# A change to a kernel

A Trainium2 kernel in raw Bass. Each change is traced through the code before it is run; then its result is given, and at the end why.

## The inputs

From the reference program:

~~~python
D_MODEL = 1024
BATCH = 1
SEQ = 256
DEPTH = 2
HEAD_DIM = 64
N_HEADS_SB = 8
N_HEADS_RET = 8
N_HEADS_SWA = 16
N_KV_SWA = 4
WINDOW = 128
Q_BLOCK = 128
RET_CHUNK = 128
ROPE_THETA = 10000.0
N_GROUPS = 4
EXPERTS_PER_GROUP = 8
N_EXPERTS = N_GROUPS * EXPERTS_PER_GROUP
TOP_K_IN_GROUP = 2
D_EXPERT = 512
MOE_BLOCK = 256
EPS = 1e-6
W_SB = N_HEADS_SB * HEAD_DIM
W_RET = N_HEADS_RET * HEAD_DIM
IN_AB = 3 * W_SB + 4 * W_RET
OUT_AB = W_SB + W_RET
W_Q_SWA = N_HEADS_SWA * HEAD_DIM
W_KV_SWA = N_KV_SWA * HEAD_DIM
IN_C = W_Q_SWA + 2 * W_KV_SWA
N_EVEN = (DEPTH + 1) // 2
N_ODD = DEPTH // 2
kernel_name = 'hybrid_sb_retnet_swa_hmoe'
_drawn_inputs = setup_inputs
def setup_inputs(seed: int = 0) -> dict:
    key = jax.random.key(seed)
    ks = jax.random.split(key, 20)
    f32 = jnp.float32
    nrm = lambda k, shape, fan_in: jax.random.normal(k, shape, f32) * (fan_in ** -0.5)
    return {
        'x': jax.random.normal(ks[0], (BATCH, SEQ, D_MODEL), f32),
        'attn_norm_g': 1.0 + 0.02 * jax.random.normal(ks[1], (DEPTH, D_MODEL), f32),
        'ffn_norm_g': 1.0 + 0.02 * jax.random.normal(ks[2], (DEPTH, D_MODEL), f32),
        'w_in_ab': nrm(ks[3], (N_EVEN, D_MODEL, IN_AB), D_MODEL),
        'w_out_ab': nrm(ks[4], (N_EVEN, OUT_AB, D_MODEL), OUT_AB),
        'ret_gn_g': 1.0 + 0.02 * jax.random.normal(ks[5], (N_EVEN, W_RET), f32),
        'w_in_c': nrm(ks[6], (N_ODD, D_MODEL, IN_C), D_MODEL),
        'b_in_c': 0.02 * jax.random.normal(ks[7], (N_ODD, IN_C), f32),
        'sinks': 0.5 * jax.random.normal(ks[8], (N_ODD, N_HEADS_SWA), f32),
        'w_out_c': nrm(ks[9], (N_ODD, W_Q_SWA, D_MODEL), W_Q_SWA),
        'b_out_c': 0.02 * jax.random.normal(ks[10], (N_ODD, D_MODEL), f32),
        'w_group': nrm(ks[11], (DEPTH, D_MODEL, N_GROUPS), D_MODEL),
        'w_expert_router': nrm(ks[12], (DEPTH, D_MODEL, N_EXPERTS), D_MODEL),
        'w_gate': nrm(ks[13], (DEPTH, N_EXPERTS, D_MODEL, D_EXPERT), D_MODEL),
        'w_up': nrm(ks[14], (DEPTH, N_EXPERTS, D_MODEL, D_EXPERT), D_MODEL),
        'w_down': nrm(ks[15], (DEPTH, N_EXPERTS, D_EXPERT, D_MODEL), D_EXPERT),
        'final_norm_g': 1.0 + 0.02 * jax.random.normal(ks[16], (D_MODEL,), f32),
    }
def setup_inputs(seed=0):
    import zlib
    import numpy as np
    out = dict(_drawn_inputs(seed))
    spreads = {}
    factors = {'sinks': 4.896, 'final_norm_g': 2.864}
    for name, (base, spread) in spreads.items():
        noise = np.random.default_rng([zlib.crc32(name.encode()), seed]).standard_normal(out[name].shape)
        drawn = base * np.exp(spread * noise) if base else spread * noise
        out[name] = __import__('jax').numpy.asarray(drawn.astype(out[name].dtype))
    for name, factor in factors.items():
        out[name] = (out[name] * factor).astype(out[name].dtype)
    return out
~~~

## The kernel

This version passes the check below. Parts that the changes do not touch are left out, as marked.

~~~python
from contextlib import ExitStack
import numpy as np
import concourse.bass as bass
from concourse import mybir
F32 = mybir.dt.float32
I32 = mybir.dt.int32
ALU = mybir.AluOpType
ACT = mybir.ActivationFunctionType
AX_X = mybir.AxisListType.X
P = 128
D = 1024
S = 256
NB = S // P
KD = D // P
HD = 64
HALF = 512
DEPTH = 2
SB_HEADS = 8
SB_GROUPS = SB_HEADS // 2
RET_HEADS = 8
TRI = 384
AB_IN = 7
AB_UNITS = AB_IN + 2
SWA_HEADS = 16
KV_HEADS = 4
C_IN = 3
C_UNITS = C_IN + 2
EXPERTS = 32
GROUPS = 4
PER_GROUP = EXPERTS // GROUPS
DE = 512
MH = DE // P
CAP = 64
PASSES = S // CAP
PAIRS = EXPERTS // 2
ROUTER = GROUPS + EXPERTS
RING = 6
# ... lines 38 to 46 stand in the diff
    inv = f32(10000.0) ** (-np.arange(0, HD, 2, dtype=f32) / f32(HD))
    ang = np.arange(S, dtype=f32)[:, None] * inv[None, :]
# ... lines 49 to 69 stand in the diff
            return ctx.enter_context(nc.semaphore(name))
        ring = sb("ring", [P, RING, UNIT])
        h = sb("h", [P, NB, D])
# ... lines 73 to 87 stand in the diff
        gate_all = sb("gate_all", [P, NB, PASSES * EXPERTS])
        tmp = sb("tmp", [P, 800])
        rounds = sb("rounds", [1, DEPTH, 2], I32)
        arena = sb("arena", [P, 16800])
        pos = [0]
        def carve(*shape, at=None):
            n = int(np.prod(shape))
            lo = pos[0] if at is None else at
            if at is None:
                pos[0] += n
            assert lo + n <= 16800
            v = arena[:, lo:lo + n]
# ... lines 100 to 104 left out
        sb_qT, sb_kT, sb_v = carve(SB_GROUPS, S), carve(SB_GROUPS, S), carve(NB, HALF)
        sb_w = carve(4, TRI)
        r_q, r_k, r_v, r_gate = (carve(NB, HALF) for _ in range(4))
        rope_a, rope_b = carve(NB, HALF), carve(NB, HALF)
        r_w = carve(2, TRI)
        catT = carve(KD, S)
        decay = carve(RET_HEADS, S)
# ... lines 112 to 115 left out
        c_q, c_k, c_v = carve(NB, D), carve(NB, KV_HEADS * 2 * HD), carve(NB, KV_HEADS * HD)
        c_in, c_a, c_b = carve(NB, HALF), carve(NB, HALF), carve(NB, HALF)
        c_kT = carve(KV_HEADS, S)
        c_s, c_p, c_pT = carve(2, TRI), carve(2, TRI), carve(2, TRI)
        c_o = carve(NB, D)
        c_min, c_sum, c_den = (carve(SWA_HEADS, NB) for _ in range(3))
        c_bin, c_bout = carve(C_IN * HALF), carve(D)
        c_qT = hnT
        attT = carve(KD, S, at=0)
        pos[0] = 0
        pick, pick_w = carve(NB, P), carve(NB, P)
        xeT = carve(KD, P)
        e_silu, e_h, e_hT = carve(DE), carve(DE), carve(MH, P)
        e_y = carve(D)
        pick_wT = carve(S)
        final_gain = carve(D, at=15700)
        spent = [0]
        def small(*shape):
            n = int(np.prod(shape))
# ... lines 135 to 141 left out
        logits = small(NB, ROUTER)
        g_max, g_sum, g_prob, g_best = (small(NB) for _ in range(4))
        g_less, g_exp, g_score, g_hot = (small(NB, GROUPS) for _ in range(4))
        e_all = small(NB, GROUPS, PER_GROUP)
        e_log, e_less, e_score, e_hot1, e_rest, e_hot2 = (small(NB, PER_GROUP) for _ in range(6))
        e_max, e_best, e_max2, e_ratio, e_den, gate1, gate2 = (small(NB) for _ in range(7))
        e_gate1, e_gate2, e_gates, e_both = (small(NB, PER_GROUP) for _ in range(4))
        chosen, gates, rank = (small(NB, GROUPS, PER_GROUP) for _ in range(3))
        fullest, fullest_all = small(1), small(1)
# ... lines 151 to 170 stand in the diff
        rooted = sem("rooted")
        rms_done = sem("rms_done")
        turned = sem("turned")
        normed = sem("normed")
        h_done = sem("h_done")
        out_ready = sem("out_ready")
        out_done = sem("out_done")
        ab = {n: sem("ab_" + n) for n in (
            "used", "act_evac", "rope_mul", "roped", "z", "log1p", "softplus", "cum", "expw",
            "weights", "av", "cat", "rq_turned", "rk_turned", "rq", "rk", "inner", "decayed", "ret_o",
            "gn", "gn_var", "gn_root", "gn_turned", "gn_cat", "out")}
        ab_landed = [sem(f"ab_landed{i}") for i in range(RING)]
        cc = {n: sem("c_" + n) for n in (
            "used", "biased", "rope_swap", "roped", "k_turned", "k", "q_turned", "q", "scores", "masked",
            "prob", "sink", "sink_exp", "p_turned", "pT", "o", "o_norm", "o_turned", "att_act", "att_dve",
            "out", "bias_h")}
        c_landed = [sem(f"c_landed{i}") for i in range(C_UNITS)]
        moe = []
        for l in range(DEPTH):
            m = {n: sem(f"m{l}_{n}") for n in (
                "logits", "group_less", "group_exp", "second", "second_exp", "chosen", "ranked", "fullest",
                "fullest_row", "rounds", "gathered", "xe", "silu", "hidden", "h_turned", "hT",
                "pickT", "pickT_sb", "y_low", "y_high", "pick", "pick_w", "used", "combined")}
            m["landed"] = [sem(f"m{l}_landed{i}") for i in range(RING)]
            moe.append(m)
        x_v = x[0].rearrange("(b p) d -> p b d", p=P)
        out_v = out[0].rearrange("(b p) d -> p b d", p=P)
        w_ab_v = w_in_ab[0].rearrange("(p k) n -> p k n", k=KD)
        w_c_v = w_in_c[0].rearrange("(p k) n -> p k n", k=KD)
        wo_ab_v = w_out_ab[0].rearrange("(u c p) n -> u p c n", u=2, p=P)
        wo_c_v = w_out_c[0].rearrange("(u c p) n -> u p c n", u=2, p=P)
        C_COLS = [2 * HALF, 0, HALF]
        OUT_BANKS = [0, 1, 6, 7]
        def slot_in(s):
# ... lines 205 to 210 stand in the diff
            return bass.AP(v.tensor, v.offset, [[0, P], [1, n]])
        def per_head(v, heads):
            return v.rearrange("p (h a c) -> p h a c", h=heads, a=2)
        def swapped(v, heads):
            ps, pn = v.ap[0]
            return bass.AP(v.tensor, v.offset + HD // 2, [[ps, pn], [HD, heads], [-HD // 2, 2], [1, HD // 2]])
        def over_heads(v, heads):
            ps, pn = v.ap[0]
            return bass.AP(v.tensor, v.offset, [[ps, pn], [0, heads], [HD // 2, 2], [1, HD // 2]])
        def spread(v, n):
            return v.unsqueeze(len(v.shape)).broadcast_to([*v.shape, n])
# ... lines 222 to 227 left out
        def of_pair(t, i):
            return spread(t[:, :, bass.ds(2 * i, 2)], CAP)
        before2 = before.unsqueeze(1).broadcast_to([P, 2, P])
        def head_rows(t, head, chunk=None):
            off = (head % 2) * HD
            return t[off:off + HD, head // 2 if chunk is None else chunk, :]
        block = ctx.enter_context(nc.Block())
        @block.sync
        def _(sp):
            def expert_unit(l, e, kind):
                one = bass.ds(e, 1)
# ... lines 239 to 251 stand in the diff
                    for j in range(RING):
# ... lines 253 to 261 stand in the diff
                    sp.wait_ge(ab["used"], u - RING + 1)
                if u < AB_IN:
                    sp.dma_start(slot_in(s), w_ab_v[:, :, u * HALF:(u + 1) * HALF]).then_inc(ab_landed[s], 16)
# ... lines 265 to 281 stand in the diff
                sp.dma_start(out_v[:, b, :], hr[:, b].rearrange("p k c -> p (k c)")).then_inc(out_done, 16)
            sp.wait_ge(out_done, 16 * NB)
        @block.gpsimd
        def _(pool):
            steps = [0]
# ... lines 287 to 300 left out
            for v, dst in enumerate((r_q, r_k)):
                pool.wait_ge(ab["rope_mul"], v + 1)
                pool.tensor_tensor(flat(dst), flat(rope_a), flat(rope_b), ALU.add).then_inc(ab["roped"], 1)
            def experts(l):
                m = moe[l]
                def weighted(i):
                    pool.tensor_tensor(pair_rows(pick_w), pair_rows(pick), of_pair(gate_all, i),
                                       ALU.mult).then_inc(m["pick_w"], 1)
# ... lines 309 to 317 left out
            link(pool.tensor_scalar(flat(gn_rstd), flat(gn_sum), HD * EPS, None, ALU.add))
            pool.tensor_tensor(flat(gn_rstd), flat(gn_rstd), minus_half[:], ALU.pow).then_inc(ab["gn_root"], 1)
# ... lines 320 to 322 left out
            for u in range(C_IN):
                heads = SB_HEADS if u else KV_HEADS
                pool.wait_ge(cc["biased"], u + 1)
                if u:
                    pool.wait_ge(cc["roped"], u)
                for b in range(NB):
                    op = pool.tensor_tensor(per_head(c_b[:, b, 0:heads * HD], heads),
# ... lines 330 to 336 stand in the diff
            inverse_rms(3)
            experts(1)
            inverse_rms(4)
        @block.scalar
        def _(act):
            steps = [0]
            def link(op):
                steps[0] += 1
# ... lines 345 to 370 stand in the diff
                    op = act.activation(dst[j], bank[2 * (u % 2) + j][:], func, scale=scale)
                op.then_inc(ab["act_evac"], 1)
            def chunks(t):
                return [flat(t[:, 2 * j:2 * j + 2, :]) for j in range(2)]
            def blocks(t):
                return [t[:, b, :] for b in range(NB)]
            def log1p(g):
                act.wait_ge(ab["z"], g + 1)
                for s in range(2):
                    t = sb_w[:, 2 * (g % 2) + s, :]
                    link(act.activation(t, bank[4 + 2 * (g % 2) + s][:, 0:TRI], ACT.Abs))
                    link(act.activation(t, t, ACT.Exp, scale=-1.0))
                    act.activation(t, t, ACT.Ln, bias=1.0).then_inc(ab["log1p"], 1)
            def stick_weights(g):
                act.wait_ge(ab["cum"], g + 1)
                for s in range(2):
                    act.activation(sb_w[:, 2 * (g % 2) + s, :], bank[4 + 2 * (g % 2) + s][:, 0:TRI],
                                   ACT.Exp).then_inc(ab["expw"], 1)
            evac(0, chunks(sb_qT), ACT.Copy, HD ** -0.5)
# ... lines 390 to 402 left out
            for j in range(2):
                op = act.activation(flat(r_kT[:, 2 * j:2 * j + 2, :]), bank[4 + j][:], ACT.Copy)
            op.then_inc(ab["rk"], 1)
            def experts(l):
                m = moe[l]
# ... lines 408 to 411 left out
                def silu(i, first=False):
                    act.wait_ge(m["used"], 3 * i + 1)
# ... lines 414 to 416 left out
                def copy_hidden(i):
                    act.wait_ge(m["h_turned"], i + 1)
                    act.activation(flat(e_hT), bank[6][:], ACT.Copy).then_inc(m["hT"], 1)
                def copy_last(i):
                    act.wait_ge(m["used"], 3 * i)
                    act.activation(e_y[:, HALF:D], bank[5][:], ACT.Copy).then_inc(m["y_high"], 1)
                    act.wait_ge(m["pickT"], i)
                    act.activation(pick_wT, bank[7][:, 0:S], ACT.Copy).then_inc(m["pickT_sb"], 1)
# ... lines 425 to 427 left out
                n = act.value_load(rounds[0:1, l, 0:1], min_val=PAIRS, max_val=PAIRS * PASSES)
                with act.Fori(1, n) as i:
                    copy_last(i)
                    silu(i)
# ... lines 432 to 437 stand in the diff
            experts(0)
            mean_squares(2)
            def turn_in(done, n, dst, banks, scale, signal):
                act.wait_ge(done, n)
                for j in range(2):
                    op = act.activation(flat(dst[:, 2 * j:2 * j + 2, :]), bank[banks[j]][:], ACT.Copy, scale=scale)
                op.then_inc(signal, 1)
            def prob(t):
# ... lines 446 to 448 left out
                for b, cols in enumerate((slice(0, P), slice(P, TRI))):
# ... lines 450 to 457 left out
            turn_in(cc["q_turned"], 1, c_qT[:, 0:4, :], (4, 5), -(HD ** -0.5), cc["q"])
            for t in range(SWA_HEADS):
                if t == 6:
                    turn_in(cc["q_turned"], 2, c_qT[:, 4:8, :], (2, 3), -(HD ** -0.5), cc["q"])
                prob(t)
            for b in range(NB):
                act.wait_ge(cc["o_turned"], 2 * b + 2)
                act.activation(attT[:, 4:8, b * P:(b + 1) * P], bank[3 + 2 * b][:].rearrange("p (c n) -> p c n", c=4),
# ... lines 466 to 470 left out
        def _(pe):
            def turn(dst, src):
                return pe.transpose(dst, src, ident)
            def turn_normed(n):
                if n == 0:
                    pe.wait_ge(early_in, 16)
# ... lines 477 to 483 left out
            def project(dst, unit):
                for b in range(NB):
                    for k in range(KD):
                        op = pe.matmul(dst[b][:], hnT[:, k, b * P:(b + 1) * P], unit[:, k, :],
                                       start=(k == 0), stop=(k == KD - 1))
                return op
            turn_normed(0)
            def in_proj(u):
                s = u % RING
                pe.wait_ge(ab_landed[s], 16 * (u // RING + 1))
# ... lines 494 to 506 left out
                op.then_inc(ab["used"], 1)
# ... lines 508 to 531 left out
            def stick_values(g):
# ... lines 533 to 535 left out
                for s in range(2):
                    head = 2 * g + s
                    t = sb_w[:, 2 * (g % 2) + s, :]
                    rows = slice(s * HD, (s + 1) * HD)
                    v = [sb_v[:, b, head * HD:(head + 1) * HD] for b in range(NB)]
                    lo, hi = (bank[4 + 2 * (g % 2) + b][rows, TRI:HALF] for b in range(NB))
# ... lines 542 to 585 left out
            def ret_values(head):
                pe.wait_ge(ab["decayed"], head + 1)
                t = r_w[:, head % 2, :]
                cols = slice(head * HD, (head + 1) * HD)
                pe.matmul(bank[4][:, cols], t[:, 0:P], r_v[:, 0, cols], start=True, stop=True)
                pe.matmul(bank[5][:, cols], t[:, P:S], r_v[:, 0, cols], start=True, stop=False)
                pe.matmul(bank[5][:, cols], t[:, S:TRI], r_v[:, 1, cols], start=False,
                          stop=True).then_inc(ab["ret_o"], 1)
            inner(0)
            for head in range(1, RET_HEADS):
                inner(head)
                ret_values(head - 1)
            ret_values(RET_HEADS - 1)
            def out_proj(t, c, b, half, unit):
                return pe.matmul(bank[OUT_BANKS[2 * b + half]][:], t[:, c, b * P:(b + 1) * P],
                                 unit[:, c % 4, half * HALF:(half + 1) * HALF], start=(c == 0), stop=(c == KD - 1))
# ... lines 602 to 604 left out
            for b in range(NB):
                for half in range(2):
                    for c in range(4):
                        op = out_proj(catT, c, b, half, slot_out(1))
            op.then_inc(ab["used"], 1)
# ... lines 610 to 615 left out
            pe.wait_ge(ab["gn_cat"], 1)
            for b in range(NB):
                for half in range(2):
                    for c in range(4, 8):
                        op = out_proj(catT, c, b, half, slot_out(2))
# ... lines 621 to 627 stand in the diff
                                       router[:, l, k, :], start=(k == 0), stop=(k == KD - 1))
                op.then_inc(m["logits"], 1)
                pe.wait_ge(m["chosen"], 1)
                one = [chosen[:, b].rearrange("p g e -> p (g e)") for b in range(NB)]
                pe.matmul(bank[1][:, 0:EXPERTS], before, one[0], start=True, stop=True)
                pe.matmul(bank[1][:, EXPERTS:2 * EXPERTS], before, one[1], start=True, stop=False)
                pe.matmul(bank[1][:, EXPERTS:2 * EXPERTS], ones[:], one[0], start=False,
                          stop=True).then_inc(m["ranked"], 1)
                def gather(i):
                    pe.wait_ge(m["pick"], i + 1)
                    for k in range(KD):
                        for b in range(NB):
                            op = pe.matmul(of_block(bank[4 + k // 4], k % 4), hr[:, b, k, :], pick[:, b, :],
                                           start=(b == 0), stop=(b == NB - 1))
                    op.then_inc(m["gathered"], 1)
# ... lines 643 to 649 stand in the diff
                            op = pe.matmul(dst[rows, :], lhsT[:, q, rows], unit[s][:, q, cols],
                                           start=(q == 0), stop=(q == steps - 1))
                    return op
                def turn_weights(i):
                    pe.wait_ge(m["pick_w"], i)
# ... lines 655 to 658 left out
                def combine(i, first=False, last=False):
# ... lines 660 to 662 left out
                    for b in range(NB):
                        for half in range(2):
                            op = pe.matmul(bank[2 * b + half][:], pick_wT[:, b * P:(b + 1) * P],
                                           e_y[:, half * HALF:(half + 1) * HALF], start=first, stop=last,
                                           skip_group_check=True)
                    if last:
                        op.then_inc(m["combined"], 1)
                def pair(i, first=False, second=False, final=False):
# ... lines 671 to 675 left out
                    both(i, 0, bank[6], xeT, KD, slice(0, DE)).then_inc(m["used"], 1)
                    if not first:
                        pe.wait_ge(m["pickT_sb"], i)
                    both(i, 1, bank[7], xeT, KD, slice(0, DE)).then_inc(m["used"], 1)
# ... lines 680 to 693 left out
                    both(i, 2, bank[4], e_hT, MH, slice(0, HALF))
                    both(i, 2, bank[5], e_hT, MH, slice(HALF, D)).then_inc(m["used"], 1)
                gather(0)
                pe.wait_ge(m["fullest"], 1)
                pe.transpose(bank[2][0:1, 0:P], fullest, ident).then_inc(m["fullest_row"], 1)
# ... lines 699 to 702 left out
                last = pe.value_load(rounds[0:1, l, 1:2], min_val=PAIRS - 1, max_val=PAIRS * PASSES - 1)
                with pe.Fori(2, last) as i:
                    pair(i)
                pair(last, final=True)
                turn_weights(n)
                combine(n, last=True)
            turn_normed(1)
            experts(0)
            turn_normed(2)
            for u in range(C_IN):
# ... lines 713 to 719 stand in the diff
                    op = turn(bank[6 + c // 2][:, (c % 2) * S + b * P:(c % 2) * S + (b + 1) * P],
                              c_k[:, b, c * P:(c + 1) * P])
            op.then_inc(cc["k_turned"], 1)
            def turn_q(j, banks):
                pe.wait_ge(cc["roped"], j + 2)
                for c in range(4):
                    for b in range(NB):
                        lo = (c % 2) * S + b * P
                        op = turn(bank[banks[c // 2]][:, lo:lo + P],
                                  c_q[:, b, j * HALF + c * P:j * HALF + (c + 1) * P])
                op.then_inc(cc["q_turned"], 1)
            turn_q(0, (4, 5))
            def swa_scores(t):
# ... lines 733 to 737 left out
                if t == SWA_HEADS // 2:
# ... lines 739 to 742 left out
                pe.matmul(dst[:, P:TRI], qT[:, P:S], kT, start=True, stop=True).then_inc(cc["scores"], 1)
# ... lines 744 to 750 left out
            def swa_values(t):
# ... lines 752 to 757 left out
                pT, dst, cols = c_pT[:, t % 2, :], bank[g % 2], slice(g * HD, (g + 1) * HD)
                lo, hi = (dst[:, b * S + (t % 4) * HD:b * S + (t % 4 + 1) * HD] for b in range(NB))
                pe.matmul(lo, pT[:, 0:P], c_v[:, 0, cols], start=True, stop=True)
                pe.matmul(hi, pT[:, P:S], c_v[:, 0, cols], start=True, stop=False)
                pe.matmul(hi, pT[:, S:TRI], c_v[:, 1, cols], start=False, stop=True).then_inc(cc["o"], 1)
            for t in range(SWA_HEADS + 3):
                if t < SWA_HEADS:
                    swa_scores(t)
                if 2 <= t < SWA_HEADS + 2:
# ... lines 767 to 772 left out
            for b in range(NB):
                for c in range(KD):
# ... lines 775 to 777 left out
            for part in range(2):
                pe.wait_ge(c_landed[C_IN + part], 16)
                if part == 0:
                    pe.wait_ge(cc["att_dve"], 2)
                else:
                    pe.wait_ge(cc["att_act"], 2)
# ... lines 784 to 790 stand in the diff
            turn_normed(3)
            experts(1)
        @block.vector
        def _(dve):
# ... lines 795 to 799 left out
            def norm(n):
                for b in range(NB):
                    dve.wait_ge(rooted, NB * n + b + 1)
                    if n < 2 * DEPTH:
                        dve.tensor_scalar(hr[:, b].rearrange("p k c -> p c k"),
                                          h[:, b, :].rearrange("p (c k) -> p c k", k=KD), rstd[:, n, b:b + 1], None,
                                          ALU.mult).then_inc(rms_done, 1)
                    else:
# ... lines 808 to 814 stand in the diff
                        dve.tensor_tensor(hnT[:, 4 * q:4 * q + 4, b * P:(b + 1) * P],
                                          bank[4 + 2 * b + q][:].rearrange("p (k c) -> p k c", k=4),
                                          spread(gains[:, n, 4 * q:4 * q + 4], P), ALU.mult).then_inc(normed, 1)
            norm(0)
            spread_normed(0)
            def softplus(g):
                for s in range(2):
                    t = sb_w[:, 2 * (g % 2) + s, :]
                    dve.wait_ge(ab["log1p"], 2 * g + s + 1)
                    link(dve.scalar_tensor_tensor(out=t, in0=bank[4 + 2 * (g % 2) + s][:, 0:TRI], scalar=0.0, in1=t,
                                                  op0=ALU.max, op1=ALU.add))
                    dve.tensor_tensor(diagonal(t), diagonal(t), before2, ALU.mult).then_inc(ab["softplus"], 1)
            def causal_weights(g):
                for s in range(2):
                    t = sb_w[:, 2 * (g % 2) + s, :]
                    dve.wait_ge(ab["expw"], 2 * g + s + 1)
                    dve.scalar_tensor_tensor(out=diagonal(t), in0=diagonal(t), scalar=3e38, in1=before2, op0=ALU.min,
                                             op1=ALU.mult).then_inc(ab["weights"], 1)
            def concat(g):
                dve.wait_ge(ab["av"], g + 1)
                for b in range(NB):
                    op = dve.tensor_copy(catT[:, g, b * P:(b + 1) * P], bank[4 + 2 * (g % 2) + b][:, TRI:HALF])
                op.then_inc(ab["cat"], 1)
            def rotate(v):
                dve.wait_ge(ab["used"], 4 + v)
                if v:
                    dve.wait_ge(ab["roped"], v)
                for b in range(NB):
                    src = bank[2 * ((3 + v) % 2) + b][:]
                    dve.tensor_tensor(per_head(rope_a[:, b, :], 8), per_head(src, 8), over_heads(cos[:, b, :], 8), ALU.mult)
                    op = dve.tensor_tensor(per_head(rope_b[:, b, :], 8), swapped(src, 8), over_heads(sin[:, b, :], 8),
                                           ALU.mult)
# ... lines 847 to 857 left out
            softplus(3)
            concat(2)
            causal_weights(3)
            dve.wait_ge(ab["rq_turned"], 1)
            for j in range(2):
# ... lines 863 to 869 stand in the diff
                    dve.wait_ge(ab["ret_o"], head - 1)
                dve.tensor_tensor(r_w[:, head % 2, 0:S], bank[2 + head % 2][:, 0:S], decay[:, head, :], ALU.mult)
                dve.tensor_tensor(r_w[:, head % 2, S:TRI], bank[2 + head % 2][:, S:TRI], decay[:, head, 0:P],
                                  ALU.mult).then_inc(ab["decayed"], 1)
            dve.wait_ge(ab["ret_o"], RET_HEADS)
            by_head = [bank[4 + b][:].rearrange("p (h e) -> p h e", e=HD) for b in range(NB)]
            heads_of = [t.rearrange("p b (h e) -> p (b h) e", e=HD) for t in (r_c, r_sq)]
# ... lines 877 to 880 left out
            for b in range(NB):
                op = dve.scalar_tensor_tensor(out=r_c[:, b].rearrange("p (h e) -> p h e", e=HD), in0=spread(gn_sum[:, b], HD),
                                              scalar=-1.0 / HD, in1=by_head[b], op0=ALU.mult, op1=ALU.add)
            link(op)
            link(dve.tensor_tensor(flat(r_sq), flat(r_c), flat(r_c), ALU.mult))
            dve.tensor_reduce(sums, heads_of[1], AX_X, ALU.add).then_inc(ab["gn_var"], 1)
            dve.wait_ge(ab["gn_root"], 1)
            link(dve.scalar_tensor_tensor(out=heads_of[0], in0=heads_of[0], scalar=HD ** 0.5, in1=spread(rs, HD),
                                          op0=ALU.mult, op1=ALU.mult))
            dve.wait_ge(ab["act_evac"], 5)
            dve.tensor_tensor(flat(r_c), flat(r_c), flat(r_gate), ALU.mult).then_inc(ab["gn"], 1)
# ... lines 892 to 898 stand in the diff
                    cols = slice(half * HALF, (half + 1) * HALF)
                    op = dve.tensor_tensor(h[:, b, cols], h[:, b, cols], bank[banks[2 * b + half]][:], ALU.add)
                op.then_inc(h_done, 1)
            dve.wait_ge(ab["out"], 1)
            residual(0, OUT_BANKS)
            dve.wait_ge(ab["used"], AB_UNITS)
            residual(1, OUT_BANKS)
            def experts(l):
                m = moe[l]
                dve.wait_ge(m["logits"], 1)
                link(dve.tensor_copy(logits, bank[0][:, 0:NB * CAP].rearrange("p (b n) -> p b n", b=NB)[:, :, 0:ROUTER]))
                link(dve.tensor_reduce(g_max, logits[:, :, 0:GROUPS], AX_X, ALU.max))
                dve.tensor_tensor(g_less, logits[:, :, 0:GROUPS], spread(g_max, GROUPS), ALU.subtract).then_inc(m["group_less"], 1)
                dve.wait_ge(m["group_less"], 1)
                link(dve.scalar_tensor_tensor(out=g_score, in0=g_less, scalar=0.0,
                                              in1=first4.unsqueeze(1).broadcast_to([P, NB, GROUPS]),
                                              op0=ALU.is_ge, op1=ALU.mult))
                link(dve.tensor_reduce(g_best, g_score, AX_X, ALU.max))
                link(dve.tensor_tensor(g_hot, g_score, spread(g_best, GROUPS), ALU.is_equal))
                link(dve.tensor_tensor(e_all, logits[:, :, GROUPS:ROUTER].rearrange("p b (g e) -> p b g e", g=GROUPS),
                                       spread(g_hot, PER_GROUP), ALU.mult))
                link(dve.tensor_reduce(e_log, e_all.rearrange("p b g e -> p b e g"), AX_X, ALU.add))
                link(dve.tensor_reduce(e_max, e_log, AX_X, ALU.max))
                link(dve.tensor_tensor(e_less, e_log, spread(e_max, PER_GROUP), ALU.subtract))
                firsts = first8.unsqueeze(1).broadcast_to([P, NB, PER_GROUP])
                link(dve.scalar_tensor_tensor(out=e_score, in0=e_less, scalar=0.0, in1=firsts, op0=ALU.is_ge, op1=ALU.mult))
                link(dve.tensor_reduce(e_best, e_score, AX_X, ALU.max))
                link(dve.tensor_tensor(e_hot1, e_score, spread(e_best, PER_GROUP), ALU.is_equal))
                link(dve.scalar_tensor_tensor(out=e_rest, in0=e_hot1, scalar=-BIG, in1=e_less, op0=ALU.mult, op1=ALU.add))
                dve.tensor_reduce(e_max2, e_rest, AX_X, ALU.max).then_inc(m["second"], 1)
                dve.wait_ge(m["second"], 1)
                link(dve.tensor_tensor(e_less, e_rest, spread(e_max2, PER_GROUP), ALU.subtract))
                link(dve.scalar_tensor_tensor(out=e_score, in0=e_less, scalar=0.0, in1=firsts, op0=ALU.is_ge, op1=ALU.mult))
                link(dve.tensor_reduce(e_best, e_score, AX_X, ALU.max))
                link(dve.tensor_tensor(e_hot2, e_score, spread(e_best, PER_GROUP), ALU.is_equal))
# ... lines 934 to 936 left out
                dve.tensor_tensor(chosen, by_group(e_both), spread(g_hot, PER_GROUP), ALU.mult).then_inc(m["chosen"], 1)
# ... lines 938 to 949 left out
                rows = rank.rearrange("p b g e -> p b (g e)")
# ... lines 951 to 971 left out
                def hidden(i):
                    dve.wait_ge(m["silu"], i + 1)
                    dve.wait_ge(m["used"], 3 * i + 2)
                    dve.tensor_tensor(e_h, e_silu, bank[7][:], ALU.mult).then_inc(m["hidden"], 1)
                def copy_low(i):
                    dve.wait_ge(m["used"], 3 * i)
                    dve.tensor_copy(e_y[:, 0:HALF], bank[4][:]).then_inc(m["y_low"], 1)
# ... lines 979 to 981 left out
                for j in range(1, PASSES):
                    op = dve.tensor_scalar(more[0:1, j - 1:j], fullest_all[0:1], CAP * j + 0.5, float(PAIRS),
                                           ALU.is_ge, ALU.mult)
# ... lines 985 to 994 left out
                last = dve.value_load(rounds[0:1, l, 1:2], min_val=PAIRS - 1, max_val=PAIRS * PASSES - 1)
                with dve.Fori(1, last) as i:
# ... lines 997 to 1000 left out
                copy_low(last)
                hidden(last)
                copy_low(n)
                dve.wait_ge(m["combined"], 1)
                for b in range(NB):
# ... lines 1006 to 1016 stand in the diff
                w = heads * HD
                dve.wait_ge(cc["used"], u + 1)
                for b in range(NB):
                    op = dve.tensor_tensor(c_in[:, b, :], bank[2 * (u % 2) + b][:], c_bin[:, C_COLS[u]:C_COLS[u] + HALF],
# ... lines 1021 to 1025 left out
                for b in range(NB):
                    op = dve.tensor_tensor(per_head(c_a[:, b, 0:w], heads), per_head(c_in[:, b, 0:w], heads),
                                           over_heads(cos[:, b, :], heads), ALU.mult)
                link(op)
                dve.wait_ge(cc["rope_swap"], u + 1)
                if u:
                    op = dve.tensor_tensor(c_q[:, :, (u - 1) * HALF:u * HALF], c_a, c_b, ALU.add)
                else:
                    for copy in range(2):
                        for b in range(NB):
                            op = dve.tensor_tensor(
                                c_k[:, b].rearrange("p (h a c) -> p h a c", h=KV_HEADS, a=2)[:, :, copy, :],
                                c_a[:, b, 0:w].rearrange("p (h c) -> p h c", c=HD),
                                c_b[:, b, 0:w].rearrange("p (h c) -> p h c", c=HD), ALU.add)
                op.then_inc(cc["roped"], 1)
            def masked(t):
# ... lines 1042 to 1044 left out
                for b, cols in enumerate((slice(0, P), slice(P, TRI))):
                    op = dve.tensor_tensor_reduce(out=c_s[:, t % 2, cols], in0=bank[4 + t % 2][:, cols],
                                                  in1=swa_mask[:, cols], scale=1.0, scalar=sink_neg[:, t:t + 1],
                                                  op0=ALU.add, op1=ALU.min, accum_out=c_min[:, t, b:b + 1])
                op.then_inc(cc["masked"], 1)
                if t % 4 == 3:
                    dve.wait_ge(cc["masked"], t + 1)
                    dve.tensor_tensor(c_den[:, t - 3:t + 1, :], c_min[:, t - 3:t + 1, :],
                                      spread(sink_neg[:, t - 3:t + 1], NB), ALU.subtract).then_inc(cc["sink"], 1)
            def copy_p(t):
# ... lines 1055 to 1057 left out
                dve.tensor_copy(c_pT[:, t % 2, :], bank[6 + t % 2][:, 0:TRI]).then_inc(cc["pT"], 1)
            def normalise(g):
# ... lines 1060 to 1065 left out
                for b in range(NB):
                    op = dve.tensor_tensor(c_o[:, b, g * S:(g + 1) * S].rearrange("p (h e) -> p h e", e=HD),
                                           bank[g % 2][:, b * S:(b + 1) * S].rearrange("p (h e) -> p h e", e=HD),
                                           spread(c_den[:, hs, b], HD), ALU.mult)
                op.then_inc(cc["o_norm"], 1)
            for t in range(SWA_HEADS + 3):
                if t < SWA_HEADS:
                    masked(t)
                if 2 <= t < SWA_HEADS + 2:
# ... lines 1075 to 1078 left out
            for b in range(NB):
                dve.wait_ge(cc["o_turned"], 2 * b + 1)
                dve.tensor_copy(attT[:, 0:4, b * P:(b + 1) * P],
                                bank[2 + 2 * b][:].rearrange("p (c n) -> p c n", c=4)).then_inc(cc["att_dve"], 1)
            dve.wait_ge(cc["bias_h"], 1)
            dve.wait_ge(cc["out"], 1)
            residual(0, OUT_BANKS)
            dve.wait_ge(cc["used"], C_UNITS)
            residual(1, OUT_BANKS)
            norm(3)
# ... lines 1089 to 1102 stand in the diff
    return run_bass_kernel_spmd(nc, [arrays], core_ids=[0]).results[0]["out"]
~~~

## The check

Each version is built for the chip and then run in the instruction-level simulator with its race detector on. The run must end, and the outputs must be finite and agree with the reference within bounds. A version can fail by a data race, a semaphore race, a deadlock, NaN or inf, wrong values, a read of memory that it has not written, or a refusal by the build. The simulator fills memory that was never written with NaN and refuses most reads of bytes that still belong to an earlier tile.

## Change 1, to the kernel above

~~~diff
--- before.py
+++ after.py
@@ -38,9 +38,10 @@
 UNIT = 4096
 EPS = 1e-6
 BIG = 1e30
-EARLY = {"ident": 128, "before": 128, "neg_from": 128, "cos": NB * HD, "sin": NB * HD}
-LATE = {"decay": RET_HEADS * S, "swa_mask": TRI, "slots": CAP, "first4": GROUPS, "first8": PER_GROUP}
-def constant_tables():
+EARLY = {"gains": 2 * DEPTH * KD, "ident": 128, "before": 128, "neg_from": 128, "cos": NB * HD, "sin": NB * HD}
+LATE = {"router": DEPTH * KD * ROUTER, "gn_gain": 4, "swa_mask": TRI, "slots": CAP, "first4": GROUPS,
+        "first8": PER_GROUP}
+def tables(attn_norm_g, ffn_norm_g, ret_gn_g, w_group, w_expert_router):
     f32 = np.float32
     p, c = np.arange(P)[:, None], np.arange(P)[None, :]
     before = (p < c).astype(f32)
@@ -49,21 +50,24 @@
     cos, sin = np.cos(ang), np.sin(ang)
     cos2 = np.concatenate([cos, cos], 1).reshape(NB, P, HD).transpose(1, 0, 2).reshape(P, -1)
     sin2 = np.concatenate([-sin, sin], 1).reshape(NB, P, HD).transpose(1, 0, 2).reshape(P, -1)
-    early = np.concatenate([np.eye(P, dtype=f32), before, before - 1, cos2, sin2], 1)
+    gains = np.stack([attn_norm_g, ffn_norm_g], 1).reshape(2 * DEPTH, P, KD).transpose(1, 0, 2).reshape(P, -1)
+    early = np.concatenate([gains, np.eye(P, dtype=f32), before, before - 1, cos2, sin2], 1)
     log_g = np.log(f32(1.0) - f32(2.0) ** (f32(-5.0) - np.arange(RET_HEADS, dtype=f32)))
     ahead = np.arange(S, dtype=f32)[None, None, :] - np.arange(P, dtype=f32)[:, None, None]
     decay = np.where(ahead >= 0, np.exp(log_g[None, :, None] * np.maximum(ahead, 0)), 0) * HD ** -0.5
     diag = np.where(c <= p, 0, BIG)
     swa = np.concatenate([diag, np.where(c > p, 0, BIG), diag], 1)
     row = np.concatenate([np.arange(CAP), np.arange(GROUPS, 0, -1), np.arange(PER_GROUP, 0, -1)])
-    late = np.concatenate([decay.reshape(P, -1), swa, np.tile(row, (P, 1))], 1)
-    return early.astype(f32), late.astype(f32)
-def hybrid_trunk(nc, x, attn_norm_g, ffn_norm_g, w_in_ab, w_out_ab, ret_gn_g, w_in_c, b_in_c, sinks,
-                 w_out_c, b_out_c, w_group, w_expert_router, w_gate, w_up, w_down, final_norm_g,
-                 early_table, late_table, out):
+    router = np.concatenate([w_group, w_expert_router], 2).reshape(DEPTH, P, KD, ROUTER)
+    router = router.transpose(1, 0, 2, 3).reshape(P, -1)
+    gn_gain = ret_gn_g[0].reshape(4, P).T
+    late = np.concatenate([router, gn_gain, swa, np.tile(row, (P, 1))], 1)
+    return early.astype(f32), late.astype(f32), decay.reshape(P, -1).astype(f32)
+def hybrid_trunk(nc, x, w_in_ab, w_out_ab, w_in_c, b_in_c, sinks, w_out_c, b_out_c, w_gate, w_up, w_down,
+                 final_norm_g, early_table, late_table, decay_table, out):
     ctx = ExitStack()
     with ctx:
-        ctx.enter_context(nc.allow_non_contiguous_dma(reason="small per-partition gains and router rows"))
+        ctx.enter_context(nc.allow_non_contiguous_dma(reason="rows of sinks and biases for every partition"))
         def sb(name, shape, dt=F32):
             return ctx.enter_context(nc.sbuf_tensor(name, shape, dt))
         def sem(name):
@@ -73,15 +77,12 @@
         hr = sb("hr", [P, NB, KD, P])
         hnT = sb("hnT", [P, KD, S])
         early = sb("early", [P, sum(EARLY.values())])
-        late = sb("late", [P, CAP + GROUPS + PER_GROUP + TRI])
+        late = sb("late", [P, sum(LATE.values())])
         ones = sb("ones", [P, P])
         neg_ones = sb("neg_ones", [P, P])
         minus_half = sb("minus_half", [P, NB * RET_HEADS])
-        gains = sb("gains", [P, 2 * DEPTH, KD])
-        gn_gain = sb("gn_gain", [P, 4])
         sinks_b = sb("sinks_b", [P, SWA_HEADS])
         sink_neg = sb("sink_neg", [P, SWA_HEADS])
-        router = sb("router", [P, DEPTH, KD, ROUTER])
         ms = sb("ms", [P, 2 * DEPTH + 1, NB])
         rstd = sb("rstd", [P, 2 * DEPTH + 1, NB])
         rank_all = sb("rank_all", [P, NB, PASSES * EXPERTS])
@@ -151,20 +152,22 @@
         more = small(PASSES - 1)
         gn_sum, gn_rstd = small(NB, RET_HEADS), small(NB, RET_HEADS)
         spot = {}
-        lo = 0
-        for name, n in EARLY.items():
-            spot[name] = early[:, lo:lo + n]
-            lo += n
+        for table, parts in ((early, EARLY), (late, LATE)):
+            lo = 0
+            for name, n in parts.items():
+                spot[name] = table[:, lo:lo + n]
+                lo += n
+        gains = spot["gains"].rearrange("p (n k) -> p n k", k=KD)
         ident, before, neg_from = spot["ident"], spot["before"], spot["neg_from"]
         cos = spot["cos"].rearrange("p (b c) -> p b c", b=NB)
         sin = spot["sin"].rearrange("p (b c) -> p b c", b=NB)
-        swa_mask = late[:, 0:TRI]
-        slots = late[:, TRI:TRI + CAP]
-        first4 = late[:, TRI + CAP:TRI + CAP + GROUPS]
-        first8 = late[:, TRI + CAP + GROUPS:TRI + CAP + GROUPS + PER_GROUP]
+        router = spot["router"].rearrange("p (l k n) -> p l k n", l=DEPTH, k=KD)
+        gn_gain, swa_mask, slots = spot["gn_gain"], spot["swa_mask"], spot["slots"]
+        first4, first8 = spot["first4"], spot["first8"]
         bank = [ctx.enter_context(nc.psum_tensor(f"bank{i}", [P, HALF], F32)) for i in range(8)]
-        x_in, early_in, late_in = sem("x_in"), sem("early_in"), sem("late_in")
-        small_in, bias_in = sem("small_in"), sem("bias_in")
+        early_in, late_in = sem("early_in"), sem("late_in")
+        x_in = [sem(f"x_in{b}") for b in range(NB)]
+        decay_in, bias_in = sem("decay_in"), sem("bias_in")
         ones_set = sem("ones_set")
         dve_step, act_step, pool_step = sem("dve_step"), sem("act_step"), sem("pool_step")
         squares = sem("squares")
@@ -205,6 +208,10 @@
             return ring[:, s, :].rearrange("p (k n) -> p k n", k=KD)
         def slot_out(s):
             return ring[:, s, :].rearrange("p (c n) -> p c n", c=4)
+        def c_slot(u):
+            return (AB_UNITS + u) % RING
+        def moe_slot(l, j):
+            return (AB_UNITS + l * C_UNITS + j) % RING
         def flat(v):
             return v.rearrange("p a b -> p (a b)")
         def row_bcast(v, n):
@@ -239,13 +246,13 @@
                 if kind < 2:
                     return (w_gate, w_up)[kind][l, one].rearrange("a (p k) n -> p (a k) n", k=KD)
                 return w_down[l, one].rearrange("a (m p) n -> p (a m) n", p=P)
-            def expert_slot(j):
-                return slot_in(j) if j < 4 else slot_out(j)
+            def expert_slot(l, j):
+                return (slot_in if j < 4 else slot_out)(moe_slot(l, j))
             def experts(l, slot_free):
                 m = moe[l]
                 for j in range(RING):
                     slot_free(j)
-                    sp.dma_start(expert_slot(j), expert_unit(l, j % 2, j // 2)).then_inc(m["landed"][j], 16)
+                    sp.dma_start(expert_slot(l, j), expert_unit(l, j % 2, j // 2)).then_inc(m["landed"][j], 16)
                 sp.wait_ge(m["rounds"], 1)
                 last = sp.value_load(rounds[0:1, l, 1:2], min_val=PAIRS - 1, max_val=PAIRS * PASSES - 1)
                 with sp.Fori(0, last) as i:
@@ -253,9 +260,10 @@
                         e = ((i + 1) % PAIRS) * 2 + j % 2
                         sp.compute_val(e * (D * DE) * 4)
                         sp.wait_ge(m["used"], 3 * i + (j // 2 + 1))
-                        sp.dma_start(expert_slot(j), expert_unit(l, e, j // 2)).then_inc(m["landed"][j], 16)
+                        sp.dma_start(expert_slot(l, j), expert_unit(l, e, j // 2)).then_inc(m["landed"][j], 16)
                 return last
-            sp.dma_start(h[:], x_v).then_inc(x_in, 16)
+            for b in range(NB):
+                sp.dma_start(h[:, b, :], x_v[:, b, :]).then_inc(x_in[b], 16)
             for u in range(AB_UNITS):
                 s = u % RING
                 if u >= RING:
@@ -265,17 +273,19 @@
                 else:
                     sp.dma_start(slot_out(s), wo_ab_v[u - AB_IN]).then_inc(ab_landed[s], 16)
             def after_ab(j):
-                sp.wait_ge(ab["used"], (j if j + RING >= AB_UNITS else j + RING) + 1)
+                sp.wait_ge(ab["used"], AB_UNITS - RING + j + 1)
             def after_c(j):
-                if j < C_UNITS:
-                    sp.wait_ge(cc["used"], j + 1)
+                if j == 0:
+                    sp.wait_ge(moe[0]["used"], 3 * last + 3)
+                else:
+                    sp.wait_ge(cc["used"], j)
             last = experts(0, after_ab)
             for u in range(C_UNITS):
                 sp.wait_ge(moe[0]["used"], 3 * last + (u // 2 + 1))
                 if u < C_IN:
-                    sp.dma_start(slot_in(u), w_c_v[:, :, C_COLS[u]:C_COLS[u] + HALF]).then_inc(c_landed[u], 16)
+                    sp.dma_start(slot_in(c_slot(u)), w_c_v[:, :, C_COLS[u]:C_COLS[u] + HALF]).then_inc(c_landed[u], 16)
                 else:
-                    sp.dma_start(slot_out(u), wo_c_v[u - C_IN]).then_inc(c_landed[u], 16)
+                    sp.dma_start(slot_out(c_slot(u)), wo_c_v[u - C_IN]).then_inc(c_landed[u], 16)
             experts(1, after_c)
             for b in range(NB):
                 sp.wait_ge(out_ready, b + 1)
@@ -330,7 +340,7 @@
                                             swapped(c_in[:, b, 0:heads * HD], heads),
                                             over_heads(sin[:, b, :], heads), ALU.mult)
                 op.then_inc(cc["rope_swap"], 1)
-            pool.wait_ge(bias_in, 48)
+            pool.wait_ge(bias_in, 64)
             for b in range(NB):
                 op = pool.tensor_tensor(h[:, b, :], h[:, b, :], c_bout, ALU.add)
             op.then_inc(cc["bias_h"], 1)
@@ -345,26 +355,17 @@
                 op.then_inc(act_step, 1)
                 act.wait_ge(act_step, steps[0])
             act.dma_start(early[:], early_table).then_inc(early_in, 16)
-            for l in range(DEPTH):
-                for j, g in ((0, attn_norm_g), (1, ffn_norm_g)):
-                    act.dma_start(gains[:, 2 * l + j, :], g[l].rearrange("(p k) -> p k", k=KD)).then_inc(small_in, 16)
-                act.dma_start(router[:, l, :, 0:GROUPS],
-                              w_group[l].rearrange("(p k) n -> p k n", k=KD)).then_inc(small_in, 16)
-                act.dma_start(router[:, l, :, GROUPS:ROUTER],
-                              w_expert_router[l].rearrange("(p k) n -> p k n", k=KD)).then_inc(small_in, 16)
-            act.dma_start(gn_gain[:], ret_gn_g[0].rearrange("(c p) -> p c", p=P)).then_inc(small_in, 16)
-            act.dma_start(sinks_b[:], row_bcast(sinks, SWA_HEADS)).then_inc(small_in, 16)
-            act.dma_start(flat(decay), late_table[:, 0:RET_HEADS * S]).then_inc(late_in, 16)
-            act.dma_start(late[:], late_table[:, RET_HEADS * S:]).then_inc(late_in, 16)
             def mean_squares(n):
                 for b in range(NB):
                     if n == 0:
-                        act.wait_ge(x_in, 16)
+                        act.wait_ge(x_in[b], 16)
                     else:
                         act.wait_ge(h_done, NB * (n - 1) + b + 1)
                     act.activation(flat(hr[:, b]), h[:, b, :], ACT.Square, scale=D ** -0.5,
                                    accum_out=ms[:, n, b:b + 1]).then_inc(squares, 1)
             mean_squares(0)
+            act.dma_start(late[:], late_table).then_inc(late_in, 16)
+            act.dma_start(flat(decay), decay_table).then_inc(decay_in, 16)
             def evac(u, dst, func, scale):
                 act.wait_ge(ab["used"], u + 1)
                 for j in range(2):
@@ -432,6 +433,7 @@
                     copy_hidden(i)
                 copy_last(n)
             mean_squares(1)
+            act.dma_start(sinks_b[:], row_bcast(sinks, SWA_HEADS)).then_inc(bias_in, 16)
             act.dma_start(c_bin, row_bcast(b_in_c, C_IN * HALF)).then_inc(bias_in, 16)
             act.dma_start(c_bout, row_bcast(b_out_c, D)).then_inc(bias_in, 16)
             act.dma_start(final_gain, row_bcast(final_norm_g, D)).then_inc(bias_in, 16)
@@ -621,7 +623,7 @@
                 op.then_inc(ab["out"] if b == 0 else ab["used"], 1)
             def experts(l):
                 m = moe[l]
-                pe.wait_ge(small_in, 160)
+                pe.wait_ge(late_in, 16)
                 for b in range(NB):
                     for k in range(KD):
                         op = pe.matmul(bank[0][:, b * CAP:b * CAP + ROUTER], hnT[:, k, b * P:(b + 1) * P],
@@ -643,7 +645,7 @@
                 def both(i, kind, dst, lhsT, steps, cols):
                     for s in range(2):
                         pe.wait_ge(m["landed"][2 * kind + s], 16 * (i + 1))
-                    unit = [(slot_out if kind == 2 else slot_in)(2 * kind + s) for s in range(2)]
+                    unit = [(slot_out if kind == 2 else slot_in)(moe_slot(l, 2 * kind + s)) for s in range(2)]
                     for q in range(steps):
                         for s in range(2):
                             rows = slice(s * CAP, (s + 1) * CAP)
@@ -713,7 +715,7 @@
                 pe.wait_ge(c_landed[u], 16)
                 if u == 2:
                     pe.wait_ge(cc["biased"], 1)
-                project(bank[2 * (u % 2):2 * (u % 2) + 2], slot_in(u)).then_inc(cc["used"], 1)
+                project(bank[2 * (u % 2):2 * (u % 2) + 2], slot_in(c_slot(u))).then_inc(cc["used"], 1)
             pe.wait_ge(cc["roped"], 1)
             for c in range(4):
                 for b in range(NB):
@@ -784,7 +786,7 @@
                 for b in range(NB):
                     for half in range(2):
                         for c in range(4 * part, 4 * part + 4):
-                            op = out_proj(attT, c, b, half, slot_out(C_IN + part))
+                            op = out_proj(attT, c, b, half, slot_out(c_slot(C_IN + part)))
                     if part and b == 0:
                         op.then_inc(cc["out"], 1)
                 op.then_inc(cc["used"], 1)
@@ -808,7 +810,7 @@
                         dve.scalar_tensor_tensor(out=flat(hr[:, b]), in0=h[:, b, :], scalar=rstd[:, n, b:b + 1],
                                                  in1=final_gain, op0=ALU.mult, op1=ALU.mult).then_inc(out_ready, 1)
             def spread_normed(n):
-                dve.wait_ge(small_in, 160)
+                dve.wait_ge(early_in, 16)
                 for b in range(NB):
                     for q in range(2):
                         dve.wait_ge(turned, 4 * n + 2 * b + q + 1)
@@ -863,7 +865,7 @@
                 op = dve.tensor_copy(flat(r_qT[:, 2 * j:2 * j + 2, :]), bank[2 + j][:])
             op.then_inc(ab["rq"], 1)
             concat(3)
-            dve.wait_ge(late_in, 32)
+            dve.wait_ge(decay_in, 16)
             for head in range(RET_HEADS):
                 dve.wait_ge(ab["inner"], head + 1)
                 if head >= 2:
@@ -892,7 +894,7 @@
             dve.wait_ge(ab["gn_turned"], 1)
             for b in range(NB):
                 op = dve.tensor_tensor(catT[:, 4:8, b * P:(b + 1) * P], bank[2 + b][:].rearrange("p (c n) -> p c n", c=4),
-                                       spread(gn_gain[:], P), ALU.mult)
+                                       spread(gn_gain, P), ALU.mult)
             op.then_inc(ab["gn_cat"], 1)
             def residual(b, banks):
                 for half in range(2):
@@ -1006,11 +1008,11 @@
                     residual(b, [0, 1, 2, 3])
             norm(1)
             spread_normed(1)
-            dve.wait_ge(late_in, 32)
+            dve.wait_ge(late_in, 16)
             experts(0)
             norm(2)
             spread_normed(2)
-            dve.wait_ge(bias_in, 48)
+            dve.wait_ge(bias_in, 64)
             link(dve.tensor_scalar(sink_neg[:], sinks_b[:], -1.0, None, ALU.mult))
             for u in range(C_IN):
                 heads = SB_HEADS if u else KV_HEADS
@@ -1089,14 +1091,16 @@
             spread_normed(3)
             experts(1)
             norm(4)
-_INS = ["x", "attn_norm_g", "ffn_norm_g", "w_in_ab", "w_out_ab", "ret_gn_g", "w_in_c", "b_in_c", "sinks",
-        "w_out_c", "b_out_c", "w_group", "w_expert_router", "w_gate", "w_up", "w_down", "final_norm_g"]
+_INS = ["x", "w_in_ab", "w_out_ab", "w_in_c", "b_in_c", "sinks", "w_out_c", "b_out_c", "w_gate", "w_up",
+        "w_down", "final_norm_g"]
+_TABLED = ["attn_norm_g", "ffn_norm_g", "ret_gn_g", "w_group", "w_expert_router"]
 def kernel(**inputs):
     import concourse.bacc as bacc
     from concourse.bass_utils import run_bass_kernel_spmd
     nc = bacc.Bacc("TRN2", target_bir_lowering=False, num_devices=1)
     arrays = {f"in_{name}": np.ascontiguousarray(inputs[name]) for name in _INS}
-    arrays["early_table"], arrays["late_table"] = constant_tables()
+    arrays["early_table"], arrays["late_table"], arrays["decay_table"] = tables(
+        *(np.asarray(inputs[name]) for name in _TABLED))
     args = [nc.dram_tensor(name, a.shape, F32, kind="ExternalInput").ap() for name, a in arrays.items()]
     args.append(nc.dram_tensor("out", (1, S, D), F32, kind="ExternalOutput").ap())
     hybrid_trunk(nc, *args)
~~~

### Trace

1. The diff, hunk by hunk.
   - Tables: `gains` joins `EARLY`; `router` and `gn_gain` join `LATE`; `decay` becomes a third table.
   - Signature: five raw inputs leave.
   - SBUF: tensors `gains`, `gn_gain`, `router` go; `late` widens.
   - Views and semaphores: `spot` covers both tables. `x_in` becomes one per block, `small_in` goes, `decay_in` comes.
   - Slots: `c_slot`, `moe_slot`; `expert_slot(l, j)`, `after_ab`, `after_c` change, with the C loads and the PE readers.
   - `x` is loaded in two DMAs.
   - Bias waits go from 48 to 64, and the `sinks_b` load moves beside the bias loads.
   - ACT queue: `late` and `decay` loads move after `mean_squares(0)`.
   - Waits: PE `experts` takes `late_in` 16, `spread_normed` takes `early_in` 16, the decay loop takes `decay_in` 16, and DVE before `experts(0)` takes `late_in` 16.
   - The `gn_gain` operand is now a view of `late`; the host builds three tables.

2. Do the table contents match the views? `early` is gains (32 columns), ident, before, neg_from, cos, sin, the order of `EARLY`. `late` is router (2·8·36 = 576), gn_gain 4, swa 384, then 64+4+8, the order of `LATE`: 1040 columns. The stacked gains reshape to `(4, P, 8)` with row 2l+j and d = 8p+k, which is the old `(p k)` load. Router rows use the same split, with group columns before expert columns. `ret_gn_g[0].reshape(4, P).T` gives column c of partition p as c·128+p, the old `(c p)`. Values agree.

3. Space: `early` +32 and `late` +580 columns against 32+4+576 removed: net zero.

4. Ring at the AB to MoE 0 boundary. `moe_slot(0, j)` = (9+j)%6 = 3,4,5,0,1,2. Last AB users: slot 3 unit 3, slot 4 unit 4, slot 5 unit 5, slot 0 unit 6, slot 1 unit 7, slot 2 unit 8. `after_ab(j)` waits for `9 - 6 + j + 1` = 4,5,6,7,8,9, and unit u raises `ab["used"]` to u+1. Each slot is free exactly then. Closed.

5. Inside the MoE loop, the load for trip i waits for `3 * i + (j // 2 + 1)`. Trip 0 gives 1,1,2,2,3,3; trip 7 gives 22,22,23,23,24,24; the last trip, last−1, gives 3·last−2 up to 3·last. PE reads `moe_slot(l, 2 * kind + s)`, the slot SP wrote for j = 2·kind+s, after `landed[2 * kind + s]` reaches 16(i+1). Layouts agree: `slot_in` for j<4, `slot_out` for kind 2. Closed.

6. MoE 0 to C. `c_slot(u)` = 3,4,5,0,1 equals `moe_slot(0, u)` for u = 0..4. The wait is `3 * last + (u // 2 + 1)`, the final read of kind u//2. PE reads `slot_in(c_slot(u))` and `slot_out(c_slot(C_IN + part))`, slots 3,4,5 and then 0,1. Closed.

7. C to MoE 1. `moe_slot(1, j)` = (14+j)%6 = 2,3,4,5,0,1. Slot 2 was last MoE 0's j=5, kind 2; `after_c(0)` waits for `3 * last + 3`. For j = 1..5 the slots are those of C units 0..4, with `cc["used"]` waits 1..5. `cc["used"]` gets three increments from projections and two from the output parts, so 5 is reached. Does `last` in `after_c` name the wrong layer? It is the outer `last = experts(0, after_ab)`; the one inside `experts` is a local. No deadlock: none of these waits needs a MoE 1 load.

8. The split x load. ACT waits for `x_in[b]` before reading `h[:, b, :]`, then increments `squares`. DVE's `norm(0)` waits for `rooted` at b+1. The body of `inverse_rms` is left out, but its count is per block, and squares for block b follow `x_in[b]`. No printed reader of h bypasses this.

9. Bias group. Four DMAs at 16 make 64, and both printed waits ask for 64, the full total. `sinks_b` is read right after DVE's wait. Closed.

10. Early group. `spread_normed` reads `gains` from `early` after `early_in` 16, the only DMA on that semaphore. `gains[:, n, 4*q:4*q+4]` is `[P, 4]` and broadcasts as before. Closed.

11. Decay. `decay_table` has its own semaphore, and the head loop reads `decay` after `dve.wait_ge(decay_in, 16)`. Closed.

12. Late readers. Router: PE waits for `late_in` 16 before its matmul. `first4`, `first8`, `swa_mask`: DVE reads them after its `late_in` 16 wait. `slots` DVE reads after the same wait; the `gn_gain` columns remain. Who orders them? The read is
    `dve.tensor_tensor(catT[:, 4:8, ...], ..., spread(gn_gain, P), ALU.mult)`
    after `dve.wait_ge(ab["gn_turned"], 1)`. It stands before `residual(0, OUT_BANKS)`, `norm(1)`, `spread_normed(1)`, and only then comes `dve.wait_ge(late_in, 16)`. Formerly `small_in` 160 in `spread_normed(0)` covered `gn_gain`; that wait became `early_in` 16, which covers another DMA.

13. Could another chain carry `late_in` to DVE in time? DVE's earlier printed waits are `rooted`, `early_in`, `turned`, AB semaphores and `decay_in`. `gn_turned` comes from PE, whose printed `late_in` wait is in `experts(l)`, after the AB output projection. ACT issues the DMA without waiting for it. Pool shows no wait on it. Some lines around are left out; no printed one supplies the edge.

14. Does `decay_in` at 16 imply that `late` landed, since ACT issues `late` first? The Trainium skill's DMA page says completion is not FIFO per issuing engine, and that a dependent access should wait for its own DMA's completion semaphore. The same page gives each engine's increment as a strongly ordered write after that engine's earlier writes. Both transfers span 128 partitions (k = 16), so on silicon the later count may in fact cover the earlier data. That argument runs through engine placement, not through a semaphore of the `late` DMA. A detector that follows semaphores has no edge from the write of `late[:, 576:580]` to the DVE read.

15. Would values go wrong? `late` is about 532 KB issued near the start; the read comes after all AB input projections and eight retention heads. The data has very likely landed, so NaN is unlikely; the unordered pair itself is the fault.

16. Weighing: slot rotation, tables, counts and space close. The one open place is the DVE read of `gn_gain` from `late` ahead of any wait on `late_in`, present on every schedule. The forecast is a data race between the ACT-queued DMA write of `late` and that read. The main doubt is whether the detector credits the same-queue order through `decay_in`.

Verdict before the run: it fails with a data race (chance of passing: 17 in 100).

### Result

The version passed the check.

## Why change 1 passed

A near version failed with a semaphore race:

~~~text
SemaphoreRace: Activation (I-359) waits for semaphore $100 x_in >= 16, which can be met by SP (I-52) (incremented it to 16) and also by SP (I-53) (incremented it to 32): on hardware the wait may pass after either.
~~~

From that version to this one:

~~~diff
--- before.py
+++ after.py
@@ -166,5 +166,6 @@
         first4, first8 = spot["first4"], spot["first8"]
         bank = [ctx.enter_context(nc.psum_tensor(f"bank{i}", [P, HALF], F32)) for i in range(8)]
-        x_in, early_in, late_in = sem("x_in"), sem("early_in"), sem("late_in")
+        early_in, late_in = sem("early_in"), sem("late_in")
+        x_in = [sem(f"x_in{b}") for b in range(NB)]
         decay_in, bias_in = sem("decay_in"), sem("bias_in")
         ones_set = sem("ones_set")
@@ -263,5 +264,5 @@
                 return last
             for b in range(NB):
-                sp.dma_start(h[:, b, :], x_v[:, b, :]).then_inc(x_in, 16)
+                sp.dma_start(h[:, b, :], x_v[:, b, :]).then_inc(x_in[b], 16)
             for u in range(AB_UNITS):
                 s = u % RING
@@ -358,5 +359,5 @@
                 for b in range(NB):
                     if n == 0:
-                        act.wait_ge(x_in, 16 * (b + 1))
+                        act.wait_ge(x_in[b], 16)
                     else:
                         act.wait_ge(h_done, NB * (n - 1) + b + 1)
~~~

The split of the `h` load could most easily have broken. SP issues one DMA per block, and ACT starts on a block before the other has to land. This version gives each load its own count: `sp.dma_start(h[:, b, :], x_v[:, b, :]).then_inc(x_in[b], 16)`, matched by `act.wait_ge(x_in[b], 16)`. Only one DMA can meet each wait.

The near version kept one `x_in` and waited for `16 * (b + 1)`. Its message says that the wait for 16 can be met by I-52 or by I-53. The skill's DMA page gives the reason on the chip: up to 16 engines each post +1 independently, so early increments of the second load can fill the count of the first, and `Square` could read part of block 0 too soon.

The other delicate place is `spread(gn_gain, P)`, read before DVE's `late_in` wait. Earlier DVE passes `dve.wait_ge(decay_in, 16)`, and ACT issues `late` before `decay`. Both span 128 partitions, hence all 16 engines, and the DMA page says each engine's increment lands only after its earlier writes, across queues. A full `decay_in` therefore implies that `late` has landed. That the checker credits this same order is likely; the pass does not show which edge it used.

The trace in hindsight. The forecast was wrong. Step 14 reached the deciding argument: `act.dma_start(late[:], late_table)` comes before `act.dma_start(flat(decay), decay_table)`, both have k = 16, and each engine's increment is strongly ordered. It then set this aside on an unchecked assumption, that the detector has no edge unless the wait names `late_in`. The page's warning against FIFO completion is illustrated with a later k = 1 DMA, which is not this shape. The 128-partition shapes of both transfers and the wait on the full 16 showed the difference before the run. Steps 13 and 16 carry the same error: step 13 lists `decay_in` among DVE's waits and still says that no printed wait supplies the edge. Step 12 states the waits correctly. Step 15 uses elapsed time, which orders nothing, only to call NaN unlikely; its closing claim that the pair is unordered is the same error.

Step 8 reached the right waits, but closed on per-block counts of `squares` and `rooted`. It never asked whether another increment could meet `x_in[b]` at 16, the fault that the near version has.

To carry over. When one load is split into several DMAs, check that each partial wait has a semaphore that only its own DMA raises, or that every increment the wait does not count is ordered after the wait or after the increments it counts. When a buffer's own wait comes after a read, check whether a waited later DMA from the same issuer uses all the same engines with a full count, before calling the read unordered.
